# A change to a kernel

A Trainium2 kernel in raw Bass. Each change is traced through the code before it is run; then its result is given, and at the end why.

## The inputs

From the reference program:

~~~python
D_MODEL = 1024
BATCH = 1
SEQ = 2048
DEPTH = 1
DEC_BATCH = 1
DEC_SEQ = 32
PAST_LEN = 1024
CHUNK = 64
MIX_WIDTH = D_MODEL
SB_WIDTH = MIX_WIDTH // 2
SB_HEAD_DIM = 64
SB_HEADS = SB_WIDTH // SB_HEAD_DIM
POOL_WIDTH = MIX_WIDTH - SB_WIDTH
POOL_WINDOWS = (2, 4, 8, 16)
POOL_GROUPS = len(POOL_WINDOWS)
POOL_GC = POOL_WIDTH // POOL_GROUPS
POOL_HIST = max(POOL_WINDOWS) - 1
IN_WIDTH = 3 * SB_WIDTH + POOL_WIDTH
D_FF = -(-8 * D_MODEL // (3 * 256)) * 256
Q_BLOCK = 128
ALPHA = (2 * DEPTH) ** 0.25
BETA = (8 * DEPTH) ** -0.25
LN_EPS = 1e-5
kernel_name = "stickbreak_pool_hybrid_stream_step"
_drawn_inputs = setup_inputs
def setup_inputs(seed: int = 0) -> dict:
    key = jax.random.key(seed)
    ks = jax.random.split(key, 16)
    f32 = jnp.float32
    nrm = lambda k_, s: jax.random.normal(k_, s, f32)
    col_scale = jnp.concatenate([jnp.ones((2 * SB_WIDTH,), f32), jnp.full((SB_WIDTH,), BETA, f32),
                                 jnp.ones((POOL_WIDTH,), f32)])
    return {
        "x_prompt": nrm(ks[0], (BATCH, SEQ, D_MODEL)),
        "x_sample": nrm(ks[1], (DEC_BATCH, DEC_SEQ, D_MODEL)),
        "cache_k": nrm(ks[2], (DEC_BATCH, PAST_LEN, SB_HEADS, SB_HEAD_DIM)),
        "cache_v": nrm(ks[3], (DEC_BATCH, PAST_LEN, SB_HEADS, SB_HEAD_DIM)) * BETA,
        "state_pool": nrm(ks[4], (DEC_BATCH, POOL_HIST, POOL_WIDTH)),
        "w_in": nrm(ks[5], (D_MODEL, IN_WIDTH)) * (D_MODEL ** -0.5) * col_scale[None, :],
        "pool_w": nrm(ks[6], (POOL_GROUPS, POOL_GC, POOL_GC)) * (POOL_GC ** -0.5),
        "pool_scale": 1.0 + 0.02 * nrm(ks[7], (POOL_WIDTH,)),
        "w_out": nrm(ks[8], (MIX_WIDTH, D_MODEL)) * (MIX_WIDTH ** -0.5) * BETA,
        "ln1_g": 1.0 + 0.02 * nrm(ks[9], (D_MODEL,)),
        "ln1_b": 0.02 * nrm(ks[10], (D_MODEL,)),
        "w_gate": nrm(ks[11], (D_MODEL, D_FF)) * (D_MODEL ** -0.5),
        "w_up": nrm(ks[12], (D_MODEL, D_FF)) * (D_MODEL ** -0.5) * BETA,
        "w_down": nrm(ks[13], (D_FF, D_MODEL)) * (D_FF ** -0.5) * BETA,
        "ln2_g": 1.0 + 0.02 * nrm(ks[14], (D_MODEL,)),
        "ln2_b": 0.02 * nrm(ks[15], (D_MODEL,)),
    }
def setup_inputs(seed=0):
    import zlib
    import numpy as np
    out = dict(_drawn_inputs(seed))
    spreads = {}
    factors = {'cache_k': 20.968,
     'pool_scale': 22.05,
     'ln1_g': 2.813,
     'ln1_b': 2.873,
     'ln2_g': 8.238,
     'ln2_b': 8.231,
     'cache_v': 4.312}
    for name, (base, spread) in spreads.items():
        noise = np.random.default_rng([zlib.crc32(name.encode()), seed]).standard_normal(out[name].shape)
        drawn = base * np.exp(spread * noise) if base else spread * noise
        out[name] = __import__('jax').numpy.asarray(drawn.astype(out[name].dtype))
    for name, factor in factors.items():
        out[name] = (out[name] * factor).astype(out[name].dtype)
    return out
~~~

## The kernel

This version passes the check below. Parts that the changes do not touch are left out, as marked.

~~~python
import itertools
from collections import namedtuple
from contextlib import ExitStack, contextmanager
import concourse.bass as bass
from concourse import mybir
F32 = mybir.dt.float32
F32R = mybir.dt.float32r
ALU = mybir.AluOpType
ACT = mybir.ActivationFunctionType
P = 128
D = 1024
KD = D // P
# ... lines 13 to 20 left out
HD = 64
# ... lines 22 to 31 left out
BW = BT * P
Item = namedtuple("Item", "block head chunk tile width first last sample macro size group")
def list_items():
    items, group = [], 0
    for b in range(BLOCKS):
        for h in range(HEADS):
            for c in range(b, -1, -1):
                m = len(items)
                items += [Item(b, h, c, t, (t + 1) * P if c == b else BW, c == b, c == 0, False, m, BT, group)
                          for t in range(BT)]
            group += 1
        if b == SAMPLE_BLOCK:
            for h in range(0, HEADS, 4):
                for c in (2, 1, 0):
                    items.append(Item(b, h, c, 0, BW if c < 2 else P, c == 2, c == 0, True, len(items), 1, group))
                group += 1
    return items
SAMPLE_BLOCK = 1
ITEMS = list_items()
# ... lines 51 to 54 left out
def build(nc, x_prompt, x_sample, xT_prompt, xT_sample, cache_kT, cache_v, state_poolT, w_in, pool_w, pool_scaleT,
# ... lines 56 to 66 left out
    vp_d = nc.dram_tensor("v_scratch", [HEADS, PT, P, 2 * HD], F32R).ap()
    vs_d = nc.dram_tensor("v_sample_scratch", [HEADS, DEC, 2 * HD], F32R).ap()
    vc_d = nc.dram_tensor("v_cache_scratch", [HEADS, CT, P, 2 * HD], F32R).ap()
    top = ExitStack()
    used = []
    def sem(n):
        used.append(nc.alloc_semaphore(name=n))
        return used[-1]
    @contextmanager
    def phase():
        with ExitStack() as ctx:
            yield ctx
            numbers = sorted(x.num for x in used)
            starts = [x for x in numbers if x - 1 not in numbers]
            ends = [x + 1 for x in numbers if x + 1 not in numbers]
            with nc.Block() as block:
                @block.sync
                def _(sp):
                    for lo, hi in zip(starts, ends):
                        sp.sem_clear(range(lo, hi))
            for x in used:
                nc.release_semaphore(x)
            used.clear()
    def sb(ctx, n, shape, dt=F32):
        return ctx.enter_context(nc.sbuf_tensor(n, shape, dt))
    with top:
        passed = nc.alloc_semaphore(name="passed")
        bank = [top.enter_context(nc.psum_tensor(f"bank{i}", [P, 512], F32)) for i in range(8)]
        ident = sb(top, "ident", [P, P])
        ident_r = sb(top, "ident_r", [P, P], F32R)
        mask = sb(top, "mask", [P, P])
        mask_r = sb(top, "mask_r", [P, P], F32R)
        maskd_r = sb(top, "maskd_r", [P, P], F32R)
        eps_t = sb(top, "eps_t", [P, 1])
        with phase() as ctx:
            stream(nc, ctx, sem, sb, passed, bank, ident, ident_r, mask, mask_r, maskd_r, eps_t, qT_d, kT_d, kcT_d,
                   vp_d, vs_d, vc_d, mixT_d, xp, xs, xT_prompt, xT_sample, cache_kT, cv, state_poolT, w_in, pool_w,
                   pool_scaleT, w_out, ln1_g, ln1_b, w_gate, w_up, w_down, ln2_g, ln2_b, yp, ys, kp_out, vp_out, ks_out, vs_out, pp_out, ps_out)
def stream(nc, ctx, sem, sb, passed, bank, ident, ident_r, mask, mask_r, maskd_r, eps_t, qT_d, kT_d, kcT_d, vp_d, vs_d, vc_d,
           mixT_d, xp, xs, xT, xT_s, ckT, cv, state, w_in, pool_w, pool_scale, w_out, ln1_g, ln1_b, w_gate, w_up, w_down,
           ln2_g, ln2_b, yp, ys, kp_out, vp_out, ks_out, vs_out, pp_out, ps_out):
    XW = BW + DEC
    SAMPLE_ROWS, SAMPLE_COLS = slice(P - 2 * DEC, P - DEC), slice(XW + DEC - P, XW + DEC)
    LOW_ROWS, LOW_COLS = slice(P - DEC, P), slice(XW, XW + DEC)
    RB, RL, RK, RV = 9, 5, 6, 3
    AT_BETA, AT_LEFT, AT_A, AT_TURN, AT_HI, AT_V = 1, 1, 2, 6, 7, 8
    DRAIN = AT_V + 4
    QW = 256
    PAIRS = FC // 2
    ROOM = 67744
    x1T = [sb(ctx, f"x1T{j}", [P, KD, XW], F32R) for j in range(2)]
    acc = [sb(ctx, f"acc{u}", [P, BT, D]) for u in range(2)]
    acc_s = sb(ctx, "acc_s", [P, D])
    acc_s_from = nc.sbuf_base - 4 * D
    s_part, s_nat = sb(ctx, "s_part", [P, HD]), sb(ctx, "s_nat", [P, P])
    gain, bias = sb(ctx, "gain", [P, D]), sb(ctx, "bias", [P, D])
    stats, mv = sb(ctx, "stats", [P, BT + 1, 2, 6]), sb(ctx, "mv", [P, BT + 1, 2])
    lnv, rstd = sb(ctx, "lnv", [P, BT + 1]), sb(ctx, "rstd", [P, BT + 1])
    zero_t = sb(ctx, "zero_t", [P, 1])
    def twice(n, dims):
        lo = sb(ctx, n, [P, *dims], F32R)
        size = 4
        for x in dims:
            size *= x
        assert size % 32 == 0
        return lo, nc.alloc_sbuf_tensor_at(n + "_raw", [P, *dims], F32, offset=nc.sbuf_base - size)
    gw = [[sb(ctx, f"gw_hi{u}", [P, KD, P], F32R), *twice(f"gw_lo{u}", (KD, P))] for u in range(4)]
    gw3_from = nc.sbuf_base - 8 * KD * P
    dw_from = nc.sbuf_base
    dw = [[sb(ctx, f"dw_hi{u}", [P, D], F32R), *twice(f"dw_lo{u}", (D,))] for u in range(2)]
    hT = [[sb(ctx, f"hT_hi{u}", [P, XW + DEC], F32R), *twice(f"hT_lo{u}", (XW,))] for u in range(2)]
    sb(ctx, "room", [P, ROOM // 4])
    room_end = nc.sbuf_base
    at = [0]
    def piece(n, dims, dt=F32R, rows=P):
        size = 4
        for x in dims:
            size *= x
        size = -(-size // 32) * 32
        at[0] += size
        assert at[0] <= ROOM
        return nc.alloc_sbuf_tensor_at(n, [rows, *dims], dt, offset=room_end - ROOM + at[0] - size)
    def again(n, dims, dt, rows=P):
        size = 4
        for d in dims:
            size *= d
        return nc.alloc_sbuf_tensor_at(n, [rows, *dims], dt, offset=room_end - ROOM + at[0] - size)
    k_st = [piece(f"k_st{u}", (BW,)) for u in range(RK)]
    v_st = [piece(f"v_st{u}", (BT, P)) for u in range(RV)]
    q_st = [piece(f"q_st{u}", (2, BW)) for u in range(2)]
    beta = [piece(f"beta{u}", (BW,), F32) for u in range(RB)]
    left = [piece(f"left{u}", (BW + 8,), F32) for u in range(RL)]
# ... lines 159 to 165 stand in the diff
    mixT = [piece(f"mixT{j}", (KD, w)) for j, w in enumerate((XW + DEC, BW))]
    wo = []
    for u in range(2):
        hi, lo = piece(f"wo_hi{u}", (KD, QW)), piece(f"wo_lo{u}", (KD, QW))
        wo.append([hi, lo, again(f"wo_raw{u}", (KD, QW), F32)])
    low = nc.alloc_sbuf_tensor_at("low_rows", [P, D], F32, offset=room_end - ROOM)
    class Places:
        def __init__(self, start, size):
            self.at, self.end = start, start + size
        def tile(self, n, dims, dt=F32R, rows=P):
            size = 4
            for x in dims:
                size *= x
            t = nc.alloc_sbuf_tensor_at(n, [rows, *dims], dt, offset=self.at)
            self.at += -(-size // 32) * 32
            assert self.at <= self.end, n
            return t
    KEY, POOLED, VALUE, QUERY = "kuvq"
    SEEN = HIST + 1
    S0 = SEEN + BW + SEEN
    first_room = Places(room_end - ROOM, ROOM)
    weights_room = Places(dw_from, 25088)
    slot3_room, acc_s_room = Places(gw3_from, 8 * KD * P), Places(acc_s_from, 4 * D)
    def staging(b, main, d_room, col_room):
        w, wide = (XW, S0 + DEC) if b == 0 else (BW, SEEN + BW)
        n = "first" if b == 0 else "later"
        return (main.tile(f"{n}_colu", (wide,), F32), [main.tile(f"{n}_lad{k}", (wide,), F32) for k in range(2)],
                [[main.tile(f"{n}_qk{u}{j}", (w,)) for j in range(2)] for u in range(2)],
                {KEY: main.tile(f"{n}_colk", (w,), F32), VALUE: col_room.tile(f"{n}_colv", (w,), F32)},
                main.tile(f"{n}_vparts", (BT, 2, 2, HD)),
                [d_room.tile(f"{n}_d{j}", (wide - SEEN,)) for j in range(2)])
    kin = slot3_room.tile("kin", (SBW,), F32)
    vin = nc.alloc_sbuf_tensor_at("vin", [P, SBW], F32, offset=gw3_from)
    kparts = slot3_room.tile("kparts", (2, SBW))
    vparts_c = nc.alloc_sbuf_tensor_at("vparts_c", [P, HEADS, 2, HD], F32R, offset=gw3_from + 4 * SBW)
    colu, lad, qk, col, vparts, d_parts = ([x, y, y, y] for x, y in zip(
        staging(0, first_room, first_room, first_room), staging(1, weights_room, acc_s_room, slot3_room)))
    vparts_s = first_room.tile("vparts_s", (2, 2, HD), F32R, DEC)
# ... lines 204 to 220 left out
    def split_count(n):
        return sum(by_vector(x) == by_vector(n) for x in range(n + 1))
# ... lines 223 to 261 left out
        b, k, c = place(n)
        assert k == kind
        return 4 * b + c
    def col_stored_before(i):
        return 16 * i + 16 * min(i, 4)
    def v_stored_before(i):
        return 32 * i + 16 * min(i, 4)
    XP = 4 * BLOCKS + 1
    def x_before(b):
        return 4 * b + (b > 0)
    PIECES_OF = [[(0, 0), (0, 1), None, (1, 0), (1, 1)]] + [[(0, 0), (0, 1), (1, 0), (1, 1)]] * (BLOCKS - 1)
    def x_raw(b, x):
        if PIECES_OF[b][x] is None:
            return acc_s[:, 0:KD * DEC].rearrange("p (k n) -> p k n", k=KD)
        h, q = PIECES_OF[b][x]
        return acc[b % 2][:, 2 * h + q, :].rearrange("p (k n) -> p k n", k=KD // 2)
    def x_part(b, x):
        if PIECES_OF[b][x] is None:
            return slice(None), slice(0, KD), slice(BW, XW)
        h, q = PIECES_OF[b][x]
        return slice(None), slice(q * KD // 2, (q + 1) * KD // 2), slice(h * BW // 2, (h + 1) * BW // 2)
    w_loaded = [sem(f"w_loaded{u}") for u in range(3)]
    x_in, x_free = [sem(f"x_in{x}") for x in range(BT + 1)], sem("x_free")
    w_hi, w_lo, first_w_lo, p_done = sem("w_hi"), sem("w_lo"), sem("first_w_lo"), sem("p_done")
    p_evicted = [sem(f"p_evicted{u}") for u in range(2)]
    p_hi, p_vhi, p_vlo = sem("p_hi"), sem("p_vhi"), sem("p_vlo")
    v_turned = sem("v_turned")
    u_link, d_made, d_hi_done, d_lo_done = (sem(f"u_{n}") for n in ("link", "d", "d_hi", "d_lo"))
    pooled, pooled_hi, pooled_lo = sem("pooled"), sem("pooled_hi"), sem("pooled_lo")
    halo_zeroed, ladder_link, ladder_done = sem("halo_zeroed"), sem("ladder_link"), sem("ladder_done")
    pre_loaded = [sem(f"pre_loaded{k}") for k in range(3)]
    parts_stored = [sem(f"parts_stored{u}") for u in range(2)]
    col_stored = {kind: sem(f"col_stored_{kind}") for kind in (KEY, VALUE)}
    v_stored, tails_stored = sem("v_stored"), sem("tails_stored")
    kc_loaded, kc_hi, kc_lo, kc_stored = (sem(f"kc_{n}") for n in ("loaded", "hi", "lo", "stored"))
    vc_loaded, vc_hi, vc_lo, vc_stored = (sem(f"vc_{n}") for n in ("loaded", "hi", "lo", "stored"))
    k_loaded, v_loaded = ([sem(f"{n}_loaded{u}") for u in range(r)] for n, r in (("k", RK), ("v", RV)))
    q_loaded = [sem(f"q_loaded{u}") for u in range(2)]
# ... lines 300 to 306 stand in the diff
    wo_loaded = [sem(f"wo_loaded{u}") for u in range(2)]
    wo_hi, wo_lo, m_sums, m_added = (sem(n) for n in ("wo_hi", "wo_lo", "m_sums", "m_added"))
    bn, var, lnd, rs, centred, normed, shifted = (
        sem(f"n_{n}") for n in ("bn", "var", "ln", "rs", "centred", "normed", "shifted"))
    x_turned, x_hi, x_lo = (sem(f"x_{n}") for n in ("turned", "hi", "lo"))
    g_loaded = [sem(f"g_loaded{u}") for u in range(4)]
    d_loaded = [sem(f"d_loaded{u}") for u in range(2)]
    g_hi, g_lo, u_lo, d_hi, d_lo = (sem(n) for n in ("g_hi", "g_lo", "u_lo", "d_hi", "d_lo"))
    gate_up, sig, silu, prod, h_hi, h_lo, down, summed = (
        sem(f"f_{n}") for n in ("gate_up", "sig", "silu", "prod", "h_hi", "h_lo", "down", "sum"))
    y_stored, filled = sem("y_stored"), sem("filled")
    last_up, last_prod, last_hi, last_lo = (sem(f"last_{n}") for n in ("up", "prod", "hi", "lo"))
    folded = sem("folded")
    blank, made, cast = sem("c_blank"), sem("c_made"), sem("c_cast")
    gain_moved, end_normed, end_shifted = sem("end_gain"), sem("end_normed"), sem("end_shifted")
    GU_BANK, D_BANK, Z_BANK, T_BANK, O_BANK = 0, 2, 4, 6, 7
    z_ring = {b: [4, 5] for b in range(BLOCKS)}
    t_ring = {b: [6] for b in range(BLOCKS)}
    z_at, z_prev, t_at, t_prev = [], [], [], []
    z_user, t_user = {}, {}
    for n, it in enumerate(ITEMS):
        k = n - BASE[it.block]
        for ring, places, prevs, users in ((z_ring[it.block], z_at, z_prev, z_user),
                                           (t_ring[it.block], t_at, t_prev, t_user)):
            places.append(ring[k % len(ring)])
            prevs.append(users.get(places[-1]))
            users[places[-1]] = n
    Load = namedtuple("Load", "slot freed_by parts_before issues done item head parts")
    k_loads, v_loads, q_loads = [], [], []
    k_of, v_of, q_of = {}, {}, {}
    sample_items = [n for n in range(N) if ITEMS[n].sample]
    def key_tiles(n):
        return ITEMS[n].width // P if ITEMS[n].sample else 1
    def add_load(loads, ring, n, head, last_user, issues, part=0, of=1):
        j = len(loads)
        old = loads[j - ring] if j >= ring else None
        parts = sum(of - 1 if loads is k_loads else key_tiles(m) - 1 for m in sample_items if m < n) + part + 1 \
            if part < of - 1 else None
# ... lines 345 to 347 left out
    for n, it in enumerate(ITEMS):
        if n == it.macro:
# ... lines 350 to 352 left out
            if it.first:
                last = max(m for m in range(N) if ITEMS[m].group == it.group)
                q_of[it.group] = add_load(q_loads, 2, n, it.head, last, 4)
    macro_of_k = {j: n for n, js in k_of.items() for j in js}
    macro_of_v = {j: n for n, js in v_of.items() for j in js}
    macro_of_q = {j: next(n for n in range(N) if ITEMS[n].group == g) for g, j in q_of.items()}
    group_last = {it.group: n for n, it in enumerate(ITEMS)}
    sample_groups = [g for g in sorted(group_last) if ITEMS[group_last[g]].sample]
    def columns(u):
        it = ITEMS[u]
# ... lines 363 to 365 left out
    def own_heads(ap):
        return bass.AP(ap.tensor, ap.offset, [ap.ap[0], [P + DEC, 4], [1, DEC]])
    def after_sample(u):
        g = ITEMS[u].group
        return g > 0 and ITEMS[group_last[g - 1]].sample
    def opens_group(u):
        it = ITEMS[u]
        return it.first and u == it.macro
    def closes_group(u):
        return group_last[ITEMS[u].group] == u
# ... lines 376 to 380 left out
        return next(g for g, (lo, hi) in enumerate(SEGMENTS) if lo <= n < hi)
# ... lines 382 to 391 left out
    def mix_count(b):
        return 4 * sum(tiles_of(a) for a in range(b))
# ... lines 394 to 399 left out
    ln_tiles = [sum(tiles_of(b) for _, b in LN[:i]) for i in range(len(LN) + 1)]
# ... lines 401 to 408 left out
    def spread(ticks, first, end):
        weights = [1 if k != ATTENTION or g != SAMPLE_BLOCK else 7 if SAMPLE_AT - 1 <= s <= SAMPLE_AT + 4
                   else 2 if SAMPLE_AT + AT_V - 1 <= s <= SAMPLE_AT + AT_V + 5 else 1 for k, g, s in ticks]
        total, before = sum(weights), 0
# ... lines 413 to 428 left out
    d_before = [2 * PAIRS * sum(tiles_of(a) for a in range(b)) for b in range(BLOCKS + 1)]
# ... lines 430 to 436 left out
    with nc.Block() as block:
        @block.sync
        def _(sp):
            def load_k(j):
# ... lines 441 to 448 left out
                rows = slice(ld.head * HD, ld.head * HD + HD)
                for half in range(2):
                    s = slice(half * HD, half * HD + HD)
                    if not it.sample:
                        src = kT_d[half, rows, it.chunk * BW:(it.chunk + 1) * BW]
                    elif it.chunk < 2:
                        src = kcT_d[half, rows, it.chunk * BW:(it.chunk + 1) * BW]
                    else:
                        src = kT_d[half, rows, SEQ:TOK]
                    w = DEC if it.sample and it.first else BW
                    sp.dma_start(r32(slot[s, 0:w]), r32(src)).then_inc(k_loaded[ld.slot], 16)
            def load_v(j):
# ... lines 461 to 464 left out
                elif ld.freed_by is not None:
                    sp.wait_ge(av_done, ld.freed_by + 1)
# ... lines 467 to 477 left out
            def load_q(j):
# ... lines 479 to 484 left out
                for x, half in ((0, 0), (0, 1), (1, 0), (1, 1)):
                    s, j = slice(half * HD, half * HD + HD), half ^ x
                    if not it.sample:
                        sp.dma_start(r32(slot[s, x, :]), r32(qT_d[j, ld.head * HD:ld.head * HD + HD,
                                                                  it.block * BW:(it.block + 1) * BW]))\
                          .then_inc(q_loaded[ld.slot], 16)
                    else:
                        row = ld.head * HD
                        sp.dma_start(own_heads(r32(slot[s, x, 0:DEC])), r32(qT_d[j, row:row + 4 * HD, SEQ:TOK]).rearrange("(h d) t -> d h t", h=4))\
                          .then_inc(q_loaded[ld.slot], 16)
            def store_o(g):
                it = ITEMS[group_last[g]]
                sp.wait_ge(o_lo_done, g + 1)
                for j, part in enumerate((o_hi, o_lo)):
                    if it.sample:
                        dst = mixT_d[j, it.head * HD:(it.head + 4) * HD, SEQ:TOK].rearrange("(h d) t -> d h t", h=4)
                        src = part[rows_for(g), 0:4 * DEC].rearrange("d (h t) -> d h t", h=4)
                    else:
                        dst = mixT_d[j, it.head * HD:(it.head + 1) * HD, it.block * BW:(it.block + 1) * BW]
                        src = part[rows_for(g), :]
                    sp.dma_start(r32(dst), r32(src)).then_inc(o_stored[g % 2], 16)
# ... lines 506 to 532 left out
            def attention(g, s):
# ... lines 534 to 538 left out
                if lo <= u < hi and closes_group(u):
                    store_o(ITEMS[u].group)
# ... lines 541 to 571 left out
            def mixing(b, m):
# ... lines 573 to 578 left out
                if m == 0:
                    groups = max(it.group for it in ITEMS if it.block == b) + 1
                    for u in range(2):
                        sp.wait_ge(o_stored[u], 32 * ((groups + 1 - u) // 2))
# ... lines 583 to 780 left out
            for u in range(2):
                sp.wait_ge(o_stored[u], 32 * ((len(group_last) + 1 - u) // 2))
        @block.tensor
        def _(pe):
            def scores(n, heads):
                it = ITEMS[n]
                z = bank[z_at[n]][:, 0:it.width]
                queries = q_loads[q_of[it.group]]
# ... lines 789 to 791 left out
                        pe.wait_ge(q_loaded[queries.slot], queries.done)
                    if z_prev[n] is not None:
                        pe.wait_ge(left_done, z_prev[n] + 1)
                    if it.block >= 1 and n - BASE[it.block] < 4:
                        pe.wait_ge(m_added, mix_count(it.block))
                for h in heads:
                    slot = keys[h].slot
                    if n == it.macro:
                        pe.wait_ge(k_loaded[slot], keys[h].done)
                    who = h if it.sample else it.tile
                    for j in range(2):
                        last = h == len(keys) - 1 and j == 1
                        if it.first and last:
                            pe.matmul(z[:, it.width - P:it.width], ident_r[:], (maskd_r if it.sample else mask_r)[:],
                                      start=False, stop=False, skip_group_check=True)
                        m = pe.matmul(z, q_st[queries.slot][:, j, who * P:(who + 1) * P], k_st[slot][:, 0:it.width],
                                      start=h == 0 and j == 0, stop=last)
                    m.then_inc(z_parts if h < len(keys) - 1 else z_done, 1)
            def turn(u):
                it = ITEMS[u]
                pe.wait_ge(a_done, it.macro + it.size)
                if t_prev[u] is not None:
                    pe.wait_ge(aT_lo, t_prev[u] + 1)
                if it.sample:
                    for b in range(it.width // P):
                        m = pe.transpose(bank[t_at[u]][:, b * P:(b + 1) * P],
                                         beta[u % RB][:, b * P:(b + 1) * P], ident[:, :])
                else:
                    kb = u - it.macro
                    for t in range(columns(u).start // P, BT):
                        m = pe.transpose(bank[t_at[u]][:, t * P:(t + 1) * P],
                                         beta[(it.macro + t) % RB][:, kb * P:(kb + 1) * P], ident[:, :])
                m.then_inc(turn_done, 1)
            def values(u, tiles=(0,)):
                it, cols = ITEMS[u], columns(u)
                out = bank[O_BANK]
                pe.wait_ge(aT_lo, u + 1)
                if opens_group(u) and it.group and 0 in tiles:
# ... lines 830 to 837 stand in the diff
                if it.sample:
                    for x in tiles:
                        ld = held[x]
                        pe.wait_ge(v_loaded[ld.slot], ld.done)
                        for j in range(2):
                            m = pe.matmul(out[:, :], aT[u % 2][j][:, x * P:(x + 1) * P],
                                          v_st[ld.slot][:, :, :].rearrange("p h x -> p (h x)"),
                                          start=opens_group(u) and x == 0 and j == 0,
                                          stop=closes_group(u) and x == len(held) - 1 and j == 1)
                        if x < len(held) - 1:
                            m.then_inc(av_parts, 1)
                    if len(held) - 1 not in tiles:
                        return
                else:
                    for j in range(2):
                        m = pe.matmul(out[:, cols], v_st[held[0].slot][:, u - it.macro, :], aT[u % 2][j][:, cols],
                                      start=opens_group(u) and j == 0, stop=closes_group(u) and j == 1)
                m.then_inc(av_done, 1)
            def turn_sample(og):
                pe.wait_ge(o_sum, og + 1)
                pe.transpose(bank[O_BANK][:, 0:P], s_nat[:, :], ident[:, :]).then_inc(s_turned, 1)
            def attention(g, s):
                lo, hi = SEGMENTS[g]
                n = lo + s
                if n < hi:
                    scores(n, range(2, 4) if ITEMS[n].sample else range(1))
                u = lo + s - AT_V
                if lo < u <= hi and opens_group(u - 1) and ITEMS[u - 1].sample and after_sample(u - 1):
                    values(u - 1)
                if lo <= u < hi and ITEMS[u].sample and not opens_group(u):
                    values(u, (0, 1))
                elif lo <= u < hi and not opens_group(u):
                    values(u)
            def first_heads(g, s):
                lo, hi = SEGMENTS[g]
                if lo + s + 1 < hi and ITEMS[lo + s + 1].sample:
                    scores(lo + s + 1, range(2))
            def turning(g, s):
# ... lines 876 to 879 left out
                if lo < u <= hi and closes_group(u - 1) and ITEMS[u - 1].sample:
                    turn_sample(ITEMS[u - 1].group)
# ... lines 882 to 955 left out
            def pool_product(n):
# ... lines 957 to 962 left out
                if b == 0:
                    outs.append((bank[O_BANK][:, P:P + DEC], slice(BW + SEEN, BW + SEEN + DEC)))
# ... lines 965 to 1047 left out
                for p in range(PAIRS):
                    if b + p == 0:
                        for i in range(8):
                            first_gate_and_up(i)
                            background(next(slot))
                    else:
                        for i in range(4):
                            gate(b, p, 0, 0, i)
                            background(next(slot))
                    if p:
                        for d in range(2 * tiles_of(b)):
                            downs(b, p - 1, d)
                            background(next(slot))
                    for e, g in ((0, 1), (1, 0), (1, 1)) if b + p else ((1, 0), (1, 1)):
                        for i in range(4):
                            gate(b, p, e, g, i)
                            background(next(slot))
                for d in range(2 * tiles_of(b)):
                    if b < BLOCKS - 1:
                        background(next(slot))
                        if d % 2 == 0:
                            turn_x(b + 1, d // 2)
                    downs(b, PAIRS - 1, d)
                    if d == 2 * BT - 2 and b < BLOCKS - 1 and tiles_of(b + 1) > BT:
                        turn_x(b + 1, BT)
        @block.scalar
        def _(act):
            def attention(g, s):
                lo, hi = SEGMENTS[g]
                u = lo + s - AT_V - 1
                if lo <= u < hi and closes_group(u) and ITEMS[u].sample:
                    og = ITEMS[u].group
                    act.wait_ge(av_done, u + 1)
                    act.wait_ge(o_sum, og)
                    for h in range(4):
                        own = slice(DEC * h, DEC * h + DEC)
                        m = act.activation(s_part[own, :], bank[O_BANK][own, h * P + HD:(h + 1) * P], ACT.Copy)
                    m.then_inc(o_low, 1)
# ... lines 1086 to 1095 stand in the diff
                    act.wait_ge(turn_done, u + 1)
                    if u >= 2:
                        act.wait_ge(av_done, u - 1)
                    act.activation(aT[u % 2][0][:, cols], bank[t_at[u]][:, cols], ACT.Copy).then_inc(aT_hi, 1)
                n = lo + s - AT_BETA
                if lo <= n < hi:
                    it = ITEMS[n]
                    z = bank[z_at[n]][:, 0:it.width]
                    act.wait_ge(z_done, n + 1)
                    if n >= RB:
                        old = ITEMS[n - RB]
                        act.wait_ge(turn_done, old.macro + old.size)
                    act.activation(beta[n % RB][:, 0:it.width], z, ACT.Sigmoid).then_inc(beta_done, 1)
                    act.activation(z, z, ACT.Sigmoid, scale=-1.0).then_inc(rest_done, 1)
                u = lo + s - AT_V - 2
                if lo <= u < hi and closes_group(u) and not ITEMS[u].sample:
                    og = ITEMS[u].group
                    act.wait_ge(o_sum, og + 1)
                    act.activation(o_hi[rows_for(og), :], o_t[rows_for(og), :], ACT.Copy).then_inc(o_hi_done, 1)
            def sample_hi(g, s):
                lo, hi = SEGMENTS[g]
                u = lo + s - AT_V - 1
                if lo <= u < hi and closes_group(u) and ITEMS[u].sample:
                    og = ITEMS[u].group
                    act.wait_ge(s_turned, sample_groups.index(og) + 1)
                    act.wait_ge(o_stored[og % 2], 32 * (og // 2))
                    act.activation(o_hi[rows_for(og), 0:P], bank[O_BANK][rows_for(og), 0:P], ACT.Copy).then_inc(o_hi_done, 1)
            def deviation(i, tiles, op):
                act.wait_ge(var, ln_tiles[i] + tiles.stop)
                act.preload_act_table_set("natural_log_exp_and_others")
                reciprocal_root(i, tiles, op)
            def reciprocal_root(i, tiles, op):
                act.wait_ge(var, ln_tiles[i] + tiles.stop)
                act.wait_ge(normed, ln_tiles[i] + (tiles.start if i == len(LN) - 1 else 0))
                act.activation(lnv[:, tiles], mv[:, tiles, 1:2].rearrange("p t a -> p (t a)"), ACT.Ln, bias=eps_t[:])\
                   .then_inc(lnd, 1)
                act.wait_ge(lnd, op + 1)
                act.activation(rstd[:, tiles], lnv[:, tiles], ACT.Exp, scale=-0.5).then_inc(rs, 1)
            def norm(i, t, op):
# ... lines 1135 to 1137 left out
                act.activation(x, x, ACT.Copy, scale=rstd[:, t:t + 1]).then_inc(normed, 1)
            def mixing(b, m):
                nt = tiles_of(b)
                for c in range(4):
                    if m == (LEAD, LEAD + 1, MIX_SUM + 2 * nt - 1, MIX_SUM + 3 * nt - 1)[c]:
                        act.wait_ge(wo_loaded[c % 2], 16 * (2 * b + c // 2 + 1))
                        hi, _, raw = wo[c % 2]
                        act.activation(hi[:], raw[:], ACT.Copy).then_inc(wo_hi, 1)
# ... lines 1146 to 1159 left out
            def second_norm(b, p, group, i):
                if b and (p, group, i) == (1, 0, 3):
                    deviation(ln_index(2, b - 1), slice(0, BT), ln_index(2, b - 1))
                if b and (p, group, i) in NORM_AT:
                    norm(ln_index(2, b - 1), NORM_AT.index((p, group, i)), ln_index(2, b - 1))
            def gate_hi(L):
                act.wait_ge(g_loaded[L % 4], 16 * (L // 4 + 1))
                act.activation(gw[L % 4][0][:], gw[L % 4][2][:], ACT.Copy).then_inc(g_hi, 1)
            def down_hi(pair, e):
                act.wait_ge(d_loaded[e], 16 * (pair + 1))
                act.activation(dw[e][0][:], dw[e][2][:], ACT.Copy).then_inc(d_hi, 1)
# ... lines 1171 to 1184 left out
            def hidden_hi(b, p, e):
# ... lines 1186 to 1188 left out
                act.activation(hT[e][0][:, 0:w], hT[e][2][:, 0:w], ACT.Copy).then_inc(h_hi, 1)
            def turned_hi(done, at, t):
                act.wait_ge(x_turned, done - XP + 1)
                cols = cols_of(t) if t < BT else slice(BW, XW)
                for q in range(2):
                    src = bank[at + q][:, :].rearrange("p (k n) -> p k n", k=4)
                    m = act.activation(x1T[0][:, 4 * q:4 * q + 4, cols], src[:, :, rows_of(t)], ACT.Copy)
                m.then_inc(x_hi, 1)
            def weights_hi(n):
                act.wait_ge(w_loaded[(n + 2) % 3], 16 * (n // 3 + 1))
                hi, _, raw = gw[(n + 2) % 3]
                act.activation(hi[:], raw[:], ACT.Copy).then_inc(w_hi, 1)
            def pieces_hi(b, x):
# ... lines 1202 to 1207 left out
                act.activation(x1T[0][x_part(b, x)], x_raw(b, x), ACT.Copy).then_inc(x_hi, 1)
            def whole(n):
# ... lines 1210 to 1215 left out
                for src, cols in evictions(b, n):
                    m = act.activation(col[b][kind][:, cols], src, ACT.Copy)
                return m
            def pair_hi(n, scale):
# ... lines 1220 to 1222 left out
                for src, cols in evictions(b, n):
                    m = act.activation(qk[b][u][0][:, cols], src, ACT.Copy, scale=scale)
                return m
            def evict(n):
# ... lines 1227 to 1231 left out
                elif kind == QUERY:
                    pair_hi(n, HD ** -0.5).then_inc(p_hi, 1)
                elif kind == VALUE:
                    whole(n).then_inc(p_evicted[n % 2], 1)
                else:
# ... lines 1237 to 1241 left out
                    for src, cols in evictions(b, n):
                        for part, to in colu_cols(cols):
                            m = act.activation(colu[b][:, to], src[:, part], ACT.Copy)
                    m.then_inc(p_evicted[n % 2], 1)
            def values_hi(n):
# ... lines 1247 to 1251 left out
                m = act.activation(vparts[b][:, :, :, 0, :], src, ACT.Copy)
                if b == 0:
                    m = act.activation(vparts_s[:, :, 0, :],
                                       bank[T_BANK][0:DEC, 0:P].rearrange("p (h d) -> p h d", h=2), ACT.Copy)
                m.then_inc(p_vhi, 1)
            def differences_hi(n):
# ... lines 1258 to 1262 left out
                act.activation(d_parts[b][0][:], lad[b][(c + 1) % 2][:, 0:S0 + DEC - SEEN if b == 0 else BW], ACT.Copy)\
                   .then_inc(d_hi_done, 1)
            def pools(b, u):
                outs = [(bank[D_BANK + 1][:, :], qk[b][u][0][:, 0:BW])]
                if b == 0:
                    outs.append((bank[O_BANK][:, P:P + DEC], qk[b][u][0][:, BW:XW]))
                return outs
            def pool_hi(n):
# ... lines 1271 to 1277 left out
                for src, to in pools(b, u):
                    m = act.activation(to, src, ACT.Copy, scale=pscale[:, c:c + 1])
                m.then_inc(pooled_hi, 1)
            def cached_keys_hi(t):
# ... lines 1282 to 1284 left out
                act.activation(kparts[:, 0, :], kin[:], ACT.Copy).then_inc(kc_hi, 1)
# ... lines 1286 to 1322 left out
            for b in range(BLOCKS):
# ... lines 1324 to 1367 left out
                            hidden_hi(b, PAIRS - 1, 1)
                        if d % 2 == 0:
                            turned_hi(XP + BT * (b + 1) + d // 2, GU_BANK, d // 2)
                        if d == 2 * BT - 2 and tiles_of(b + 1) > BT:
                            turned_hi(XP + BT * (b + 1) + BT, GU_BANK, BT)
                else:
                    for n, (first, w) in enumerate(chunks(b)):
                        if n == 0:
                            act.wait_ge(last_prod, 1)
                        else:
                            act.wait_ge(prod, 2 * PAIRS * BLOCKS)
                        cols = slice(first, first + w)
                        act.activation(hT[1][0][:, cols], hT[1][2][:, cols], ACT.Copy).then_inc((last_hi, h_hi)[n], 1)
            last = ln_index(2, BLOCKS - 1)
            act.wait_ge(par_loaded, 32 * (last + 1))
            act.wait_ge(prod, 2 * PAIRS * BLOCKS)
            for half in range(2):
                act.activation(bank[Z_BANK + half][:], gain[:, half * 512:half * 512 + 512], ACT.Copy).then_inc(gain_moved, 1)
            act.preload_act_table_set("natural_log_exp_and_others")
            for t in range(BT):
                reciprocal_root(last, slice(t, t + 1), last + t)
                norm(last, t, last + t)
            reciprocal_root(last, slice(BT, BT + 1), last + BT)
            act.wait_ge(rs, last + BT + 1)
            for half in range(2):
                x = acc_s[:, half * 512:half * 512 + 512]
                act.wait_ge(centred, ln_tiles[last] + BT + 1)
                act.activation(x, x, ACT.Copy, scale=rstd[:, BT:BT + 1]).then_inc(end_normed, 1)
        @block.vector
        def _(dve):
            def attention(g, s):
                lo, hi = SEGMENTS[g]
                u = lo + s - AT_V - 1
                if lo <= u < hi and closes_group(u) and ITEMS[u].sample:
                    og = ITEMS[u].group
                    dve.wait_ge(o_low, og + 1)
                    dve.wait_ge(s_turned, sample_groups.index(og))
# ... lines 1405 to 1423 stand in the diff
                    dve.wait_ge(aT_hi, u + 1)
                    dve.tensor_tensor(aT[u % 2][1][:, cols], bank[t_at[u]][:, cols], r32(aT[u % 2][0][:, cols]),
                                      ALU.subtract).then_inc(aT_lo, 1)
                n = lo + s - AT_LEFT
                if lo <= n < hi:
                    w, out = ITEMS[n].width, left[n % RL]
                    dve.wait_ge(rest_done, n + 1)
                    dve.wait_ge(carry_done, n + 1)
                    if n >= RL:
                        dve.wait_ge(a_done, n - RL + 1)
                    dve.tensor_tensor_scan(out[:, 0:w][:, ::-1], bank[z_at[n]][:, 0:w][:, ::-1],
                                           zero_t[:, 0:1].broadcast_to([P, w]), out[:, w:w + 1],
                                           ALU.mult, ALU.max).then_inc(left_done, 1)
                u = lo + s - AT_V - 2
                if lo <= u < hi and closes_group(u) and not ITEMS[u].sample:
                    og = ITEMS[u].group
                    dve.wait_ge(o_hi_done, og + 1)
                    rows = rows_for(og)
                    dve.tensor_tensor(o_lo[rows, :], o_t[rows, :], r32(o_hi[rows, :]), ALU.subtract).then_inc(o_lo_done, 1)
            def sample_lo(g, s):
                lo, hi = SEGMENTS[g]
                u = lo + s - AT_V - 1
                if lo <= u < hi and closes_group(u) and ITEMS[u].sample:
                    og = ITEMS[u].group
                    rows = rows_for(og)
                    dve.wait_ge(o_hi_done, og + 1)
                    dve.tensor_tensor(o_lo[rows, 0:P], bank[O_BANK][rows, 0:P], r32(o_hi[rows, 0:P]), ALU.subtract)\
                       .then_inc(o_lo_done, 1)
            def statistics(i, t):
                b, x = LN[i][1], ln_tiles[i] + t
                for half in range(2):
                    m = dve.bn_stats(stats[:, t, half, :], tile(b, t)[:, half * 512:half * 512 + 512])
                m.then_inc(bn, 1)
                dve.wait_ge(bn, x + 1)
                dve.sem_inc(passed, 1)
                dve.bn_aggr(mv[:, t, :], stats[:, t, :, :].rearrange("p a b -> p (a b)")).then_inc(var, 1)
            def centre(i, t):
                x = tile(LN[i][1], t)
# ... lines 1462 to 1465 left out
            def fold(done):
                dve.tensor_copy(low[SAMPLE_ROWS, :], acc_s[LOW_ROWS, :]).then_inc(folded, 1)
                dve.wait_ge(folded, done + 1)
            def add_fold(done):
                dve.tensor_tensor(acc_s[SAMPLE_ROWS, :], acc_s[SAMPLE_ROWS, :], low[SAMPLE_ROWS, :], ALU.add).then_inc(folded, 1)
                dve.wait_ge(folded, done + 2)
            def mixing(b, m):
# ... lines 1473 to 1479 left out
                if 0 <= j < 4 * nt:
# ... lines 1481 to 1485 left out
                    dve.scalar_tensor_tensor(x, x, ALPHA, bank[Z_BANK + j % 2][:, 0:QW], ALU.mult, ALU.add)\
# ... lines 1487 to 1541 left out
            def add_down(b, p, d):
# ... lines 1543 to 1546 left out
                if p == 0:
                    m = dve.scalar_tensor_tensor(x, x, ALPHA, bank[D_BANK + index % 2][:], ALU.mult, ALU.add)
                else:
                    dve.wait_ge(summed, index - 2 * tiles_of(b) + 1)
                    m = dve.tensor_tensor(x, bank[D_BANK + index % 2][:], x, ALU.add)
                m.then_inc(summed, 1)
            def second_norm(b, p, group, i):
                if b and (p, group, i) in STATS_AT:
                    t = STATS_AT.index((p, group, i))
                    dve.wait_ge(summed, d_before[b] - 2 * BT + 2 * t + 2)
                    statistics(ln_index(2, b - 1), t)
                if b and (p, group, i) in CENTRE_AT:
                    centre(ln_index(2, b - 1), CENTRE_AT.index((p, group, i)))
# ... lines 1560 to 1563 left out
            def pair_lo(n):
# ... lines 1565 to 1567 left out
                for src, cols in evictions(b, n):
# ... lines 1569 to 1571 left out
                    else:
                        m = dve.scalar_tensor_tensor(lo, src, HD ** -0.5, r32(hi), ALU.mult, ALU.subtract)
# ... lines 1574 to 1607 left out
            def pool_lo(n):
# ... lines 1609 to 1612 left out
                if b == 0:
                    outs.append((bank[O_BANK][:, P:P + DEC], slice(BW, XW)))
# ... lines 1615 to 1625 left out
            def turned_lo(done, at, t):
                dve.wait_ge(x_hi, done + 1)
                cols = cols_of(t) if t < BT else slice(BW, XW)
                for q in range(2):
                    src = bank[at + q][:, :].rearrange("p (k n) -> p k n", k=4)
# ... lines 1631 to 1774 left out
            for half in range(2):
                x = acc_s[:, half * 512:half * 512 + 512]
                dve.wait_ge(end_normed, half + 1)
                dve.tensor_tensor(x, x, bias[:, half * 512:half * 512 + 512], ALU.add).then_inc(end_shifted, 1)
        @block.gpsimd
        def _(pool):
# ... lines 1781 to 1816 left out
            def affine(i, t):
# ... lines 1818 to 1821 left out
                if t < BT:
                    pool.tensor_tensor(x, x, bias[:], ALU.add).then_inc(shifted, 1)
                else:
                    pool.wait_ge(shifted, done)
                    pool.tensor_tensor(x[SAMPLE_ROWS, :], x[SAMPLE_ROWS, :], bias[SAMPLE_ROWS, :], ALU.add).then_inc(shifted, 1)
# ... lines 1827 to 1833 left out
            def second_norm(b, p, group, i):
                if b and (p, group, i) in SHIFT_AT:
                    affine(ln_index(2, b - 1), SHIFT_AT.index((p, group, i)))
# ... lines 1837 to 1853 left out
            def ladder_step(n, x):
# ... lines 1855 to 1868 left out
                if x <= c:
                    back, dst, src = 1 << x, lad[b][x % 2], lad[b][(x + 1) % 2] if x else here
                    link(pool.tensor_tensor(dst[:, 2 * back - 1:end], src[:, 2 * back - 1:end],
                                            src[:, back - 1:end - back], ALU.add))
# ... lines 1873 to 1950 left out
def kernel(**inputs):
# ... lines 1952 to 1968 left out
    def by_head(a):
        return by_token(a).reshape(1, -1, HEADS, HD)
    return y, ys, by_head(k), by_head(v), by_token(pool), by_head(ks), by_head(vs), by_token(pools)
~~~

## The check

Each version is built for the chip and then run in the instruction-level simulator with its race detector on. The run must end, and the outputs must be finite and agree with the reference within bounds. A version can fail by a data race, a semaphore race, a deadlock, NaN or inf, wrong values, a read of memory that it has not written, or a refusal by the build. The simulator fills memory that was never written with NaN and refuses most reads of bytes that still belong to an earlier tile.

## Change 1, to the kernel above

~~~diff
--- before.py
+++ after.py
@@ -159,7 +159,7 @@
     aT = [[piece(f"aT{u}{j}", (BW,)) for j in range(2)] for u in range(2)]
     o_hi, o_lo = piece("o_hi", (BW,)), piece("o_lo", (BW,))
     o_t = again("o_t", (BW,), F32)
-    o_top = nc.alloc_sbuf_tensor_at("o_top", [P, BW], F32, offset=room_end - ROOM + at[0] - 8 * BW)
+    o_part = nc.alloc_sbuf_tensor_at("o_part", [HD, BW], F32, offset=room_end - ROOM + at[0] - 8 * BW)
     def rows_for(g):
         return slice(0, HD) if g % 2 == 0 else slice(HD, P)
     at[0] = 0
@@ -300,7 +300,7 @@
     q_zeroed, z_parts, av_parts = sem("q_zeroed"), sem("z_parts"), sem("av_parts")
     z_done, beta_done, rest_done, left_done, carry_done, a_done, turn_done, aT_hi, aT_lo, av_done = (
         sem(f"a_{n}") for n in ("z", "beta", "rest", "left", "carry", "a", "turn", "aT_hi", "aT_lo", "av"))
-    o_low, o_high, o_sum, o_hi_done, o_lo_done = (sem(f"o_{n}") for n in ("low", "high", "sum", "hi", "lo"))
+    o_low, o_sum, o_hi_done, o_lo_done = (sem(f"o_{n}") for n in ("low", "sum", "hi", "lo"))
     o_stored = [sem(f"o_stored{u}") for u in range(2)]
     s_turned = sem("s_turned")
     mixT_loaded, x_loaded, par_loaded = sem("mixT_loaded"), sem("x_loaded"), sem("par_loaded")
@@ -830,8 +830,7 @@
                     if after_sample(u):
                         pe.wait_ge(o_lo_done, it.group)
                     else:
-                        pe.wait_ge(o_low, it.group)
-                        pe.wait_ge(o_high, it.group)
+                        pe.wait_ge(o_sum, it.group)
                 held = [v_loads[j] for j in v_of[it.macro]]
                 if u == it.macro and not it.sample:
                     pe.wait_ge(v_loaded[held[0].slot], held[0].done)
@@ -1086,10 +1085,8 @@
                 elif lo <= u < hi and closes_group(u):
                     og = ITEMS[u].group
                     act.wait_ge(av_done, u + 1)
-                    rows = rows_for(og)
-                    if og > 1:
-                        act.wait_ge(o_stored[og % 2], 32 * (og // 2))
-                    act.activation(o_t[rows, :], bank[O_BANK][HD:P, :], ACT.Copy).then_inc(o_low, 1)
+                    act.wait_ge(o_sum, og)
+                    act.activation(o_part[:, :], bank[O_BANK][HD:P, :], ACT.Copy).then_inc(o_low, 1)
                 u = lo + s - AT_HI
                 if lo <= u < hi:
                     cols = columns(u)
@@ -1405,19 +1402,14 @@
                     for h in range(4):
                         own = slice(DEC * h, DEC * h + DEC)
                         m = dve.tensor_tensor(s_nat[own, rows_for(og)], bank[O_BANK][own, h * P:h * P + HD], s_part[own, :], ALU.add)
-                        if h == 2:
-                            m.then_inc(o_high, 1)
                     m.then_inc(o_sum, 1)
                 elif lo <= u < hi and closes_group(u):
                     og = ITEMS[u].group
-                    dve.wait_ge(av_done, u + 1)
                     rows = rows_for(og)
                     if og > 1:
                         dve.wait_ge(o_stored[og % 2], 32 * (og // 2))
-                    dve.tensor_copy(o_top[rows, :], bank[O_BANK][0:HD, :]).then_inc(o_high, 1)
-                    dve.wait_ge(o_high, og + 1)
                     dve.wait_ge(o_low, og + 1)
-                    dve.tensor_tensor(o_t[rows, :], o_top[rows, :], o_t[rows, :], ALU.add).then_inc(o_sum, 1)
+                    dve.tensor_tensor(o_t[rows, :], bank[O_BANK][0:HD, :], o_part[:, :], ALU.add).then_inc(o_sum, 1)
                 u = lo + s - AT_HI
                 if lo <= u < hi:
                     cols = columns(u)
~~~

### Trace

1. The diff, hunk by hunk.
 - Allocation: `o_top`, [P, BW], becomes `o_part`, [HD, BW], at the same offset `room_end - ROOM + at[0] - 8 * BW`.
 - Semaphores: `o_high` is dropped; `o_low` and `o_sum` stay.
 - PE `values`: the non-sample opening wait becomes `o_sum >= it.group`.
 - ACT close: the `o_stored` wait goes, a wait `o_sum >= og` comes, and the copy of bank 7 partitions 64 to 127 goes to `o_part` instead of `o_t[rows, :]`.
 - DVE sample branch: the `o_high` increment at h == 2 goes.
 - DVE close: the `av_done` wait, the `tensor_copy` to `o_top` and the `o_high` wait go; one `tensor_tensor` reads bank 7 partitions 0 to 63 and `o_part`, and writes `o_t[rows, :]`.

2. Where does `o_part` lie? The last pieces before it are `o_hi, o_lo = piece("o_hi", (BW,)), piece("o_lo", (BW,))`. A bank row is 512 fp32 and is copied whole into BW columns, so BW = 512 and each piece takes 2048 bytes, already a multiple of 32. With T for `at[0]`, `o_hi` is at T-4096..T-2048 and `o_lo` at T-2048..T. `o_t` is made by `again`, so it covers `o_lo`. `8 * BW` is 4096, so `o_part` covers exactly the bytes of `o_hi`, in partitions 0 to 63. The old `o_top` covered `o_hi` too, but was used only at `[rows, :]`, the rows of the group at hand.

3. Which rows does each group use? `rows_for(g)` gives 0..63 for an even group and 64..127 for an odd one. Formerly group 1 put its scratch in `o_top[64:128]`, over `o_hi[64:128]`, apart from group 0's rows. Now group 1 writes `o_part[0:64]`, which is `o_hi[0:64]`, the rows in which group 0 keeps its high part. The question is whether anything makes that write follow the last read of group 0's high part.

4. Hand run for block 0. Each head has one chunk and BT = 4 tiles (512 / 128), so group 0 closes at item 3 and group 1 at item 7.
 - ACT at the tick with u = 3: `act.wait_ge(av_done, 4)`, `act.wait_ge(o_sum, 0)`, writes `o_part`, `o_low` = 1.
 - DVE: waits `o_low >= 1`, writes `o_t[0:64]`, `o_sum` = 1.
 - ACT, one tick on (`AT_V - 2`): waits `o_sum >= 1`, writes `o_hi[0:64]` from `o_t`, `o_hi_done` = 1.
 - DVE: waits `o_hi_done >= 1`, writes `o_lo[0:64]`, `o_lo_done` = 1.
 - SP `store_o(0)`: waits `o_lo_done >= 1`, starts DMAs whose sources are `o_hi[0:64, :]` and `o_lo[0:64, :]`, each adding 16 to `o_stored[0]`, which ends at 32.
 - ACT at u = 7, group 1: `act.wait_ge(av_done, 8)`, `act.wait_ge(o_sum, 1)`, then writes `o_part`, that is `o_hi[0:64]`.

5. Does `o_sum >= 1` cover the store of group 0? That increment comes from the DVE sum of step 4, which precedes the ACT copy into `o_hi`, the DVE subtract and the store. It is therefore met before the DMA has been started. `av_done >= 8` comes from a PE matmul of item 7; PE's waits in `values` are on `aT_lo`, `v_loaded` and, at an opening, `o_sum`. None is on `o_stored`.

6. Could SP's queue order help, since later K, V or Q loads are issued after `store_o(0)` and PE waits for them? It does not close the matter. The Trainium skill's page on DMA states that two DMAs are not ordered by their queue or engine, and that the ordering a kernel author has is the completion semaphore. A later load's full count says nothing about the store having read its source on all its engines. SP's printed waits on `o_stored` are those in `mixing` at m == 0 and at the end, neither between items 3 and 7. Part of SP's `attention` is left out; no printed line there carries the store's completion to ACT.

7. A middle group, og = 2, even. Its ACT write to `o_part` again falls on `o_hi[0:64]`. The store of group 0 must be complete for it. DVE waits `o_stored[0] >= 32` for og = 2, but it then waits for `o_low`, which ACT has already raised after writing; the wait sits after the write that needs it. ACT's own `o_sum >= 2` reaches group 1's sum, before which no `o_stored` wait ran, as `og > 1` is false there. So these waits do not give even groups the order either. At og = 3, `o_sum >= 3` implies the wait for group 0's store made before group 2's sum, but group 2's store, reading `o_hi[0:64]`, is uncovered. The pattern repeats to the last non-sample group. The removed line `act.wait_ge(o_stored[og % 2], 32 * (og // 2))` formerly ran ahead of ACT's own write.

8. Is `o_t` safe? DVE writes `o_t[rows]` over `o_lo[rows]` after `dve.wait_ge(o_stored[og % 2], 32 * (og // 2))`: for og = 3 that is `o_stored[1] >= 32`, the two DMAs of group 1. Those rows are the group's own, so this part is ordered.

9. Bank 7. PE's next opening waits `o_sum >= it.group`, and `o_sum` follows the DVE read, which follows `o_low`, which follows the ACT read. ACT's read and DVE's read are now in sequence instead of in parallel. DVE has dropped `av_done`, but `o_low >= og + 1` is raised after ACT waited on `av_done >= u + 1`, so the order holds through ACT.

10. Counts and operands. `o_sum` gains one per group in both branches, and `o_low` one per group in both, so the thresholds og and og + 1 fit. For DVE, one input is PSUM starting at partition 0 and one SBUF at partition 0: one PSUM tensor, which the PSUM page allows. No cycle appears: ACT waits for the previous group's sum, which for a non-sample group needs only that group's `o_low` and, for og > 1, an older store.

11. What would the hardware do with the overlap? ACT could overwrite group 0's high part while the DMA is reading it into `mixT_d`; the time between the two could also hide that, so wrong values are not certain. The missing order is present on every schedule, and the race detector compares exactly such accesses.

12. Weighing: the scratch moved from the group's own rows to fixed rows 0..63 of `o_hi`, while the `o_stored` wait left ACT. The forecast is a data race between the ACT write of `o_part` for group 1 and the DMA read of `o_hi[0:64]` in `store_o(0)`. Wrong values rank behind it, and space, counts and bank 7 raise nothing.

Verdict before the run: it fails with a data race (chance of passing: 6 in 100).

### Result

The version failed with a data race.

~~~text
RaceCondition: Single-core race (core 0)
WRITE(o_part_89) without proper synchronization with prior op READ(o_hi_86) that updates o_stored0 to 16, but this WRITE only waited on o_stored0 >= 0. The prior op is SDMA packets on HWDGE queue of SP (qSPDynamicHW) engines 0,1,2,3,4,5,6,7,8,9,10,11,12,13,14,15 (#171 on engine 0).
Prior Instruction I-383 :  SP DMACopy wait:S[o_lo]>=1 out=[dt.float32@mixT_scratch_set:[[2080, 64], [1, 512]]] in=[dt.float32@o_hi_86_set:[[512, 64], [1, 512]]] queue=qSPDynamicHW mode=Copy oob_is_err=True cce_op=AluOpType.bypass single_packet=False ant_dge_precooked=False  update:S[o_stored0]+=16
Current Instruction I-19464 : ACT Activation wait:S[o_sum]>=1 out=[dt.float32@o_part_89_set:[[512, 64], [1, 512]]] in=[dt.float32@bank7_set+32768:[[512, 64], [1, 512]], 0, 1, 0] func=ActivationFunctionType.Copy  update:S[o_low]++1
~~~

## Trying a fix

Steps 3, 5 and 7 found it: ACT's `o_part_89` write, behind `o_sum>=1`, races I-383's `o_hi_86` read, which raises `o_stored0`. The fixed rows set it off. A repair returns scratch to `rows_for(og)` and ACT's two-groups-back wait, avoiding a tighter wait on group og - 1's store.

~~~diff
--- before.py
+++ after.py
@@ -160,5 +160,5 @@
     o_hi, o_lo = piece("o_hi", (BW,)), piece("o_lo", (BW,))
     o_t = again("o_t", (BW,), F32)
-    o_part = nc.alloc_sbuf_tensor_at("o_part", [HD, BW], F32, offset=room_end - ROOM + at[0] - 8 * BW)
+    o_part = nc.alloc_sbuf_tensor_at("o_part", [P, BW], F32, offset=room_end - ROOM + at[0] - 8 * BW)
     def rows_for(g):
         return slice(0, HD) if g % 2 == 0 else slice(HD, P)
@@ -1087,5 +1087,7 @@
                     act.wait_ge(av_done, u + 1)
                     act.wait_ge(o_sum, og)
-                    act.activation(o_part[:, :], bank[O_BANK][HD:P, :], ACT.Copy).then_inc(o_low, 1)
+                    if og > 1:
+                        act.wait_ge(o_stored[og % 2], 32 * (og // 2))
+                    act.activation(o_part[rows_for(og), :], bank[O_BANK][HD:P, :], ACT.Copy).then_inc(o_low, 1)
                 u = lo + s - AT_HI
                 if lo <= u < hi:
@@ -1410,5 +1412,5 @@
                         dve.wait_ge(o_stored[og % 2], 32 * (og // 2))
                     dve.wait_ge(o_low, og + 1)
-                    dve.tensor_tensor(o_t[rows, :], bank[O_BANK][0:HD, :], o_part[:, :], ALU.add).then_inc(o_sum, 1)
+                    dve.tensor_tensor(o_t[rows, :], bank[O_BANK][0:HD, :], o_part[rows, :], ALU.add).then_inc(o_sum, 1)
                 u = lo + s - AT_HI
                 if lo <= u < hi:
~~~

Each group now overwrites only its own rows of `o_hi`, after both stores of group og - 2 have landed; groups 0 and 1 find no earlier store there. Space and counts stay unchanged, and the single DVE sum remains. The new risk is the odd-group sum, whose PSUM input starts at partition 0 and SBUF input at 64. The Trainium skill's VectorE page has the compiler compare SBUF starts only, so a pass is likely. Chance of passing: 85 in 100.

The patched version passed the check.

The run confirms that own rows with the wait two groups back satisfy the detector, and that the sum builds for odd groups with PSUM starting at partition 0 and SBUF at 64; the patched version was not run on a chip. The patch cures the fault. It gives up the fixed-row tile and ACT's freedom from `o_stored`. Fixed rows with a wait on the latest even group's store were another place, untried.

## Why change 1 failed

An engine instruction that overwrites a DMA's source must be ordered after that DMA's read, usually by a wait on its completion semaphore, made by the instruction itself or by one that it is ordered after. The Trainium skill's DMA page names that semaphore as the ordering available. Before the change the scratch over `o_hi` was `o_top`: it was used only in the closing group's own rows, and for og > 1 DVE, which wrote it, waited on `o_stored` first. ACT's wait guarded its write to `o_t`, over `o_lo`. A chip could store damaged high parts; not run.

The trace in hindsight. Steps 3, 4 and 5 decided the case, and they hold: the move to fixed rows, then the exact pair of accesses that the message names.

Step 6 rested partly on left-out SP lines; the message settles that no wait there carries the store to ACT for group 1. Its sentence that a later load's full count says nothing about the store's read is too strong: within one ring a later packet's write comes after an earlier packet's read, so a later load on the same queue that uses every engine of the store would, once waited for, order that read. The later pair of step 7 at og = 3 agrees with the printed waits, but the message stops at the first pair, so this run did not show it. Its sentence "The pattern repeats to the last non-sample group" is too wide. At the first group of each later block PE's `scores` waits `pe.wait_ge(m_added, mix_count(it.block))`, and SP's `mixing` waits for every `o_stored` of the block before, so that group is probably ordered through `av_done`, though the lines between are left out.

Step 8, step 9 and the counts of step 10 are borne out in the simulator by the patched version, which keeps those lines. The operands of step 10 changed: for odd groups the SBUF input now starts at partition 64. Steps 1, 5 and 9 are loose on PE's opening wait: it is on `o_sum` unless the group before is a sample group, and then it is on `o_lo_done`; this does not touch item 7.

To carry over. When a scratch tile that shares bytes with a DMA source is moved, or its writer changes, check that each write to it is ordered after every earlier store that reads those bytes, by a wait on the store's completion semaphore or through an instruction that is itself ordered after the store. A semaphore raised before the store was issued does not serve.
